# A change to a kernel

A Trainium2 kernel in Tile for eight cores. Each change is traced through the code before it is run; then its result is given, and at the end why.

## The inputs

From the reference program:

~~~python
D_MODEL = 1024
BATCH = 1
SEQ = 1024
DEPTH = 1
SSD_HEADS = 16
SSD_HEAD_DIM = 64
SSD_INNER = SSD_HEADS * SSD_HEAD_DIM
SSD_GROUPS = 2
SSD_STATE = 128
SSD_BC = SSD_GROUPS * SSD_STATE
SSD_CONV = 4
SSD_CONV_DIM = SSD_INNER + 2 * SSD_BC
SSD_CHUNK = 128
DT_MIN = 0.001
DT_MAX = 0.1
ATT_HEADS = 16
ATT_KV_HEADS = 4
ATT_HEAD_DIM = 64
ATT_INNER = ATT_HEADS * ATT_HEAD_DIM
IDX_HEADS = 8
IDX_DIM = 64
TOPK_MAX = 256
Q_BLOCK = 128
MIX_WIDTH = SSD_INNER + ATT_INNER
IN_SPLITS = (SSD_INNER, SSD_CONV_DIM, SSD_HEADS,
             ATT_INNER, ATT_KV_HEADS * ATT_HEAD_DIM, ATT_KV_HEADS * ATT_HEAD_DIM,
             IDX_HEADS * IDX_DIM, IDX_DIM, IDX_HEADS)
D_IN_PROJ = sum(IN_SPLITS)
D_FF = 2816
FFN_CONV = 3
LN_EPS = 1e-5
RMS_EPS = 1e-5
DEEPNORM_ALPHA = (2 * DEPTH) ** 0.25
DEEPNORM_BETA = (8 * DEPTH) ** -0.25
kernel_name = "hymba_ssd_dsa_convffn_deepnorm"
_first_inputs = setup_float32
_narrow_inputs = setup_float32
~~~

The reference program's inputs, by name, type and shape, before any split over the cores:

~~~text
x: bfloat16 [1, 1024, 1024]
w_in: bfloat16 [1, 1024, 4696]
ssd_conv_w: bfloat16 [1, 4, 1536]
ssd_conv_b: bfloat16 [1, 1536]
dt_bias: bfloat16 [1, 16]
a_log: bfloat16 [1, 16]
d_skip: bfloat16 [1, 16]
ssd_norm_g: bfloat16 [1, 1024]
idx_k_norm_g: bfloat16 [1, 64]
idx_k_norm_b: bfloat16 [1, 64]
w_out: bfloat16 [1, 2048, 1024]
ln1_g: bfloat16 [1, 1024]
ln1_b: bfloat16 [1, 1024]
ffn_w_up: bfloat16 [1, 1024, 5632]
ffn_conv_w: bfloat16 [1, 3, 5632]
ffn_conv_b: bfloat16 [1, 5632]
ffn_w_down: bfloat16 [1, 2816, 1024]
ln2_g: bfloat16 [1, 1024]
ln2_b: bfloat16 [1, 1024]
~~~

## The kernel

This version passes the check below.

~~~python
import concourse.bass as bass
from concourse import mybir
from concourse.masks import make_identity
BF = mybir.dt.bfloat16
F32 = mybir.dt.float32
I8 = mybir.dt.int8
I16 = mybir.dt.int16
I32 = mybir.dt.int32
ALU = mybir.AluOpType
ACTF = mybir.ActivationFunctionType
AX = mybir.AxisListType
RG = [list(range(8))]
ALPHA = 2.0 ** 0.25
NEG = -1.0e30
INVIS = -1.875
INVIS_KEY = -0x3FF0
SC_SCALE = 2.0 ** -60
TOPK = 256
MASK8 = -128.0
DMA_DEPTH = 3
def input_shard_spec():
    return {"x": (None, ("core_a", "core_b", "hbm"), None)}
def kernel(tc, ins, outs):
    nc = tc.nc
    V, S, G, PE, SP = nc.vector, nc.scalar, nc.gpsimd, nc.tensor, nc.sync
    out = outs[0]
    x = ins["x"]
    w_in = ins["w_in"][0]
    w_out = ins["w_out"][0]
    w_up = ins["ffn_w_up"][0]
    w_dn = ins["ffn_w_down"][0]
    import contextlib
    es = contextlib.ExitStack()
    with es:
        const = es.enter_context(tc.sbuf_pool(name="const", bufs=1))
        wpool = es.enter_context(tc.sbuf_pool(name="w", bufs=1))
        work = es.enter_context(tc.sbuf_pool(name="work", bufs=1))
        two = es.enter_context(tc.sbuf_pool(name="two", bufs=2))
        psA = es.enter_context(tc.psum_pool(name="psA", bufs=2))
        psB = es.enter_context(tc.psum_pool(name="psB", bufs=2))
        def ps1(shape, dt=F32, tag="ps1"):
            return psA.tile(shape, dt, name=tag, tag=tag)
        def ps2(shape, dt=F32):
            return psB.tile(shape, dt, name="ps2", tag="ps2")
        def wslot(name="wslot"):
            return wpool.tile([128, 8192], BF, name=name, tag="wslot", bufs=8)
        def f4(name):
            return work.tile([128, 1024], F32, name=name, tag="f4", bufs=3)
        def b2(name, dt=BF):
            return work.tile([128, 1024], dt, name=name, tag="b2", bufs=5)
        class Carve:
            def __init__(self, t):
                self.t, self.o = t, 0
            def take(self, n):
                v = self.t[:, self.o:self.o + n]
                self.o += n
                assert self.o <= 8192
                return v
        ident = const.tile([128, 128], BF, name="ident")
        make_identity(nc, ident[:])
        iot = f4("iot")
        G.iota(iot[:], [[1, 1024]], base=0, channel_multiplier=-1, allow_small_or_imprecise_dtypes=True)
        def sync_after(i, trig):
            tc.add_manual_dep(
                i.ins, trig.ins.name,
                mybir.DependencyInfo(mybir.DependencyClass.Sync, mybir.DependencyReason.DATA),
                reason="bandwidth",
            )
        def order(i, prev):
            tc.add_manual_dep(
                i.ins, prev.ins.name,
                mybir.DependencyInfo(mybir.DependencyClass.NoSync, mybir.DependencyReason.DATA),
                reason="order",
            )
        wq_hist = []
        def wload(dst, src):
            i = SP.dma_start(out=dst, in_=src)
            if wq_hist:
                order(i, wq_hist[-1])
            if len(wq_hist) >= DMA_DEPTH:
                sync_after(i, wq_hist[-DMA_DEPTH])
            wq_hist.append(i)
            return i
        def kview(c0, n):
            return w_in[:, c0:c0 + n].rearrange("(k p) c -> p k c", p=128)
        wA = wslot("wA")[:].rearrange("p (k c) -> p k c", c=1024)
        xTall = wslot("xTall")[:].rearrange("p (r f) -> p r f", f=1024)
        wsm = Carve(wslot("wsm"))
        wKW = wsm.take(8 * 72).rearrange("p (k c) -> p k c", c=72)
        wDT = wsm.take(8 * 16).rearrange("p (k c) -> p k c", c=16)
        wBC = wsm.take(8 * 512).rearrange("p (k c) -> p k c", c=512)
        xr = const.tile([128, 1024], BF, name="xr")
        wload(xr[:], x[0])
        wload(wKW, kview(4624, 72))
        wload(wDT, kview(2560, 16))
        SP.dma_start(out=wA[:, :, 512:1024], in_=kview(4112, 512))
        wload(wBC[:, 0:4, :], kview(2048, 512)[:, 0:4, :])
        pid = SP.partition_id()
        pr1 = const.tile([60, 128], BF, name="pr1")
        pr4 = const.tile([24, 128], BF, name="pr4")
        pr2 = const.tile([88, 128], BF, name="pr2")
        pr3 = const.tile([88, 128], BF, name="pr3")
        hb = const.tile([128, 4, 64], BF, name="hb")
        S.dma_start(out=hb[:, 1, :], in_=ins["idx_k_norm_g"][0].partition_broadcast(128))
        S.dma_start(out=hb[:, 2, :], in_=ins["idx_k_norm_b"][0].partition_broadcast(128))
        nhalf = const.tile([128, 1], F32, name="nhalf")
        V.memset(nhalf[:], -0.5)
        warm = work.tile([128, 1], F32, name="warm")
        def preload(func, prevs):
            i = S.activation(warm[:], nhalf[:], func)
            for p in prevs:
                order(i, p)
            return i
        i_pre = preload(ACTF.Exp, [])
        order(S.dma_start(out=pr1[0:48, :], in_=ins["ssd_conv_w"][0].rearrange("j (t p) -> (j t) p", p=128)), i_pre)
        S.dma_start(out=pr1[48:60, :], in_=ins["ssd_conv_b"][0].rearrange("(t p) -> t p", p=128))
        S.dma_start(out=hb[:, 0, 0:16], in_=ins["dt_bias"][0].partition_broadcast(128))
        S.dma_start(out=hb[:, 0, 16:32], in_=ins["a_log"][0].partition_broadcast(128))
        S.dma_start(out=hb[:, 0, 32:48], in_=ins["d_skip"][0].partition_broadcast(128))
        ones1 = const.tile([1, 128], F32, name="ones1")
        V.memset(ones1[:], 1.0)
        onesm = const.tile([128, 128], BF, name="onesm")
        V.memset(onesm[:], 1.0)
        onesf = const.tile([128, 128], F32, name="onesf")
        V.memset(onesf[:], 1.0)
        pidi = const.tile([1, 1], I32, name="pidi")
        vpid = V.partition_id()
        V.store(pidi[:], vpid)
        pidf1 = const.tile([1, 1], F32, name="pidf1")
        V.tensor_copy(pidf1[:], pidi[:])
        p_pid = ps1([128, 1])
        PE.matmul(p_pid[:], ones1[:], pidf1[:], start=True, stop=True)
        pidf = const.tile([128, 1], F32, name="pidf")
        V.tensor_copy(pidf[:], p_pid[:])
        first = const.tile([128, 1], F32, name="first")
        V.tensor_scalar(out=first[:], in0=pidf[:], scalar1=0.5, scalar2=None, op0=ALU.is_ge)
        t128 = const.tile([128, 1], F32, name="t128")
        V.tensor_scalar(out=t128[:], in0=pidf[:], scalar1=128.0, scalar2=None, op0=ALU.mult)
        def rstd(dst, var_ap, scale, eps):
            tmp = work.tile([128, dst.shape[1]], F32, name="rstmp", tag="rstmp%d" % dst.shape[1])
            V.tensor_scalar(out=tmp[:], in0=var_ap, scalar1=scale, scalar2=eps, op0=ALU.mult, op1=ALU.add)
            G.tensor_tensor(out=dst, in0=tmp[:], in1=nhalf[:].to_broadcast([128, dst.shape[1]]), op=ALU.pow)
        def tcols(src, n, name, chained=False):
            p = ps1([128, n], BF)
            i_t = PE.transpose(p[:], src[0:n, :], ident[0:n, 0:n])
            if chained:
                chain(i_t)
            t = const.tile([128, n], F32, name=name)
            S.copy(t[:], p[:])
            return t
        xT = work.tile([128, 1040], BF, name="xT", tag="xt")[:, 0:1024]
        def keep_warm0(n, prev=None):
            p = ps1([128, 512], tag="px")
            for _ in range(n):
                i = PE.matmul(p[:], ident[:], ident[:].unsqueeze(1).to_broadcast([128, 4, 128]), start=True, stop=True)
                if prev is not None:
                    order(i, prev)
            return i
        p_x = ps1([128, 8, 128], BF)
        for k in range(8):
            i_x = PE.transpose(p_x[:, k, :], xr[:, k * 128:(k + 1) * 128], ident[:])
        V.tensor_copy(xT[:, 0:512], p_x[:, 0:4, :].rearrange("p a b -> p (a b)"))
        V.tensor_copy(xT[:, 512:1024], p_x[:, 4:8, :].rearrange("p a b -> p (a b)"))
        def xk(k):
            return xT[:, k * 128:(k + 1) * 128]
        ssd1 = Carve(wslot("ssd1"))
        ssd2 = Carve(wslot("ssd2"))
        LTf = ssd1.take(2048)
        Exf = ssd1.take(2048)
        LT = LTf.rearrange("p (c l) -> p c l", l=128)
        Ex = Exf.rearrange("p (a l) -> p a l", a=2)
        Cpf = ssd1.take(2048)
        Cp = Cpf.rearrange("p (a l) -> p a l", a=2)
        xdt = ssd1.take(1024)
        xw = ssd1.take(1024)
        pre = ssd2.take(1028)
        brow = ssd2.take(1024)
        xrow = ssd2.take(1024)
        incl = ssd2.take(1024).rearrange("p (a d c) -> p a d c", a=2, c=8)
        xTh = ssd2.take(8 * 131).rearrange("p (k f) -> p k f", f=131)
        bco = ssd2.take(4 * 131).rearrange("p (t f) -> p t f", f=131)
        cmask = brow
        cbT = ssd2.take(1024).rearrange("p (c l) -> p c l", l=128)
        G.tensor_copy(xTh[:, :, 3:131], xT.rearrange("p (k f) -> p k f", f=128))
        def allgather(dst, src):
            with tc.collective(replica_groups=RG, shared_outs=[dst], sems=1) as cc:
                (recv,) = cc.sems
                inc = cc.remote_dma_broadcast_einops(dst, src, remote_sem=recv, repeat="R p f -> S p R f")
                cc.wait_inc(recv, inc, acquire=[dst])
                return cc.last_trigger
        def alltoall(dst, src):
            with tc.collective(replica_groups=RG, shared_outs=[dst], sems=1) as cc:
                (recv,) = cc.sems
                inc = cc.remote_dma_broadcast_einops(dst, src, remote_sem=recv, rearrange="R p S f -> S p R f")
                trig = cc.last_trigger
                cc.wait_inc(recv, inc, acquire=[dst])
                return trig
        def exchange(pairs):
            with tc.collective(replica_groups=RG, shared_outs=[d for d, _ in pairs], sems=len(pairs)) as cc:
                incs = [cc.remote_dma_broadcast_einops(d, a, remote_sem=sm, rearrange="R p S f -> S p R f") for (d, a), sm in zip(pairs, cc.sems)]
                for (d, _), n, sm in zip(pairs, incs, cc.sems):
                    cc.wait_inc(sm, n, acquire=[d])
        p_ki = ps1([128, 72])
        for k in range(8):
            i_kim = PE.matmul(p_ki[:], xk(k), wKW[:, k, :], start=(k == 0), stop=(k == 7))
        wi = const.tile([128, 8], F32, name="wi")
        V.tensor_copy(wi[:], p_ki[:, 64:72])
        st = work.tile([128, 6], F32, name="st")
        mv = work.tile([128, 2], F32, name="mv")
        V.bn_stats(st[:], p_ki[:, 0:64])
        V.bn_aggr(mv[:], st[:])
        dsend = const.tile([128, 8, 4], BF, name="dsend")
        drecv = const.tile([128, 8, 4], BF, name="drecv")
        p_dt = ps1([128, 8, 2])
        for k in range(8):
            i_dt = PE.matmul(p_dt[:].rearrange("p s a -> p (s a)"), xk(k), wDT[:, k, :], start=(k == 0), stop=(k == 7))
        i_w = keep_warm0(4, i_dt)
        rki = work.tile([128, 1], F32, name="rki")
        rstd(rki[:], mv[:, 1:2], 1.0, 1e-5)
        V.tensor_copy(dsend[:, :, 0:2], p_dt[:])
        V.tensor_tensor(out=dsend[:, :, 2:4], in0=p_dt[:], in1=dsend[:, :, 0:2], op=ALU.subtract)
        kin = work.tile([128, 64], F32, name="kin")
        V.tensor_scalar(out=kin[:], in0=p_ki[:, 0:64], scalar1=mv[:, 0:1], scalar2=rki[:], op0=ALU.subtract, op1=ALU.mult)
        V.tensor_tensor(out=kin[:], in0=kin[:], in1=hb[:, 1, :], op=ALU.mult)
        ki2 = work.tile([128, 2, 64], BF, name="ki2")
        V.tensor_tensor(out=ki2[:], in0=kin[:].unsqueeze(1).to_broadcast([128, 2, 64]),
                        in1=hb[:, 2, :].unsqueeze(1).to_broadcast([128, 2, 64]), op=ALU.add)
        p_kt = ps1([128, 128], BF)
        i_kt = PE.transpose(p_kt[:], ki2[:].rearrange("p a b -> p (a b)"), ident[:])
        ki_send = const.tile([128, 128], BF, name="ki_send")
        i_ki = V.tensor_copy(ki_send[:], p_kt[:])
        kiT = const.tile([128, 8, 128], BF, name="kiT", tag="t2a")
        early = work.tile([128, 4096], BF, name="early", tag="c8")
        dcv = early[:, 0:2560].rearrange("p (i f) -> p i f", f=128)
        qiz = early[:, 2560:3584].rearrange("p (c h f) -> p c h f", c=4, h=2)
        pc1 = tcols(pr1, 60, "pc1")
        gp = G.partition_id()
        gprev = (gp + 7) % 8
        pcx = const.tile([128, 5], F32, name="pcx")
        G.tensor_copy(pcx[:].unsqueeze(2), pc1[:].rearrange("p (j t) -> p j t", t=12)[:, :, bass.ds(gp, 1)])
        with tc.collective(replica_groups=RG, shared_outs=[xTall, kiT[:], drecv[:]], sems=3) as cc:
            sem_x, sem_k, sem_d = cc.sems
            inc_k = cc.remote_dma_broadcast_einops(kiT[:], ki_send[:], remote_sem=sem_k, repeat="R p f -> S p R f")
            inc_d = cc.remote_dma_broadcast_einops(drecv[:], dsend[:], remote_sem=sem_d, rearrange="R p S f -> S p R f")
            inc_x = cc.remote_dma_broadcast_einops(xTall, xT, remote_sem=sem_x, repeat="R p f -> S p R f")
            trig_x = cc.last_trigger
            cc.wait_inc(sem_k, inc_k, acquire=[kiT[:]])
            cc.wait_inc(sem_d, inc_d, acquire=[drecv[:]])
            for i in list(range(4, 20)) + list(range(4)):
                j, t = i % 4, i // 4
                wcol = pc1[:, j * 12 + 7 + t:j * 12 + 8 + t] if t else pcx[:, j:j + 1]
                i_pool = G.tensor_scalar(out=dcv[:, i, :], in0=ident[:], scalar1=wcol, scalar2=1.0, op0=ALU.mult, op1=ALU.mult)
                order(i_pool, trig_x)
            wait_x = cc.wait_inc(sem_x, inc_x, acquire=[xTall])
            order(wait_x, i_pool)
        order(G.tensor_scalar(out=xTh[:, :, 0:3], in0=xTall[:, bass.ds(gprev, 1), :].rearrange("p o (k f) -> p (o k) f", f=128)[:, :, 125:128],
                              scalar1=first[:], scalar2=1.0, op0=ALU.mult, op1=ALU.mult), wait_x)
        dtx = work.tile([128, 8, 2], F32, name="dtx")
        order(G.tensor_tensor(out=dtx[:], in0=drecv[:, :, 0:2], in1=drecv[:, :, 2:4], op=ALU.add), wait_x)
        G.tensor_tensor(out=dtx[:], in0=dtx[:], in1=hb[:, 0, bass.ds(gp * 2, 2)].unsqueeze(1).to_broadcast([128, 8, 2]), op=ALU.add)
        dtx = dtx[:].rearrange("p c a -> p (c a)")
        dta = work.tile([128, 16], F32, name="dta")
        dtm = work.tile([128, 16], F32, name="dtm")
        alog = work.tile([128, 2], F32, name="alog")
        G.tensor_scalar(out=dta[:], in0=dtx, scalar1=0.0, scalar2=-2.0, op0=ALU.max, op1=ALU.mult)
        G.tensor_tensor(out=dta[:], in0=dta[:], in1=dtx, op=ALU.add)
        order(G.tensor_copy(alog[:], hb[:, 0, bass.ds(gp * 2 + 16, 2)]), wait_x)
        i_pool = G.tensor_scalar(out=dtm[:], in0=dtx, scalar1=0.0, scalar2=1.0, op0=ALU.max, op1=ALU.mult)
        def wslice(c0):
            t = wsm.take(1024).rearrange("p (k c) -> p k c", c=128)
            return t, wload(t, w_in[:, bass.ds(c0, 128)].rearrange("(k p) c -> p k c", p=128))
        V.memset(qiz, 0.0)
        p_qi = ps1([128, 4, 128], tag="px")
        for ct in range(4):
            for k in range(8):
                i_m = PE.matmul(p_qi[:, ct, :], wA[:, k, 512 + ct * 128:640 + ct * 128], xk(k), start=(k == 0), stop=(k == 7))
                if ct == 0 and k == 0:
                    order(i_m, i_kt)
        i_qz = S.copy(qiz[0:64, :, 0, :], p_qi[0:64])
        V.tensor_copy(qiz[64:128, :, 1, :], p_qi[64:128])
        sync_after(wload(wBC[:, 4:8, :], kview(2048, 512)[:, 4:8, :]), i_qz)
        wXS, _ = wslice(1024 + pid * 128)
        wload(wA[:, :, 0:512], kview(3600, 512))
        wQ, _ = wslice(2576 + pid * 128)
        wZ, _ = wslice(pid * 128)
        fcw = ins["ffn_conv_w"][0].rearrange("j (t p) -> (j t) p", p=128)
        SP.dma_start(out=pr4[0:8, :], in_=ins["ln1_g"][0].rearrange("(t p) -> t p", p=128))
        SP.dma_start(out=pr4[8:16, :], in_=ins["ln1_b"][0].rearrange("(t p) -> t p", p=128))
        SP.dma_start(out=pr4[16:24, :], in_=ins["ssd_norm_g"][0].rearrange("(t p) -> t p", p=128))
        SP.dma_start(out=pr2[:], in_=fcw[0:88, :])
        SP.dma_start(out=pr3[0:44, :], in_=fcw[88:132, :])
        SP.dma_start(out=pr3[44:88, :], in_=ins["ffn_conv_b"][0].rearrange("(t p) -> t p", p=128))
        dg = b2("dg")
        for h in range(8):
            order(V.tensor_scalar(out=dg[:, h * 128:(h + 1) * 128], in0=ident[:], scalar1=wi[:, h:h + 1], scalar2=SC_SCALE, op0=ALU.mult, op1=ALU.mult), i_ki)
        order(V.tensor_scalar(out=cmask, in0=iot[:], scalar1=t128[:], scalar2=INVIS, op0=ALU.is_gt, op1=ALU.mult), i_ki)
        tri = const.tile([128, 128], F32, name="tri")
        i_tri = V.tensor_scalar(out=tri[:], in0=iot[:, 0:128], scalar1=0.0, scalar2=None, op0=ALU.is_ge)
        order(i_tri, i_ki)
        mneg = const.tile([128, 128], BF, name="mneg")
        order(V.tensor_scalar(out=mneg[:], in0=iot[:, 0:128], scalar1=0.0, scalar2=NEG, op0=ALU.is_lt, op1=ALU.mult), i_ki)
        sel = const.tile([48, 16], BF, name="sel")
        order(V.tensor_tensor(out=sel[:], in0=ident[0:48, 0:16], in1=ident[0:48, 16:32], op=ALU.add), i_ki)
        V.tensor_tensor(out=sel[:], in0=sel[:], in1=ident[0:48, 32:48], op=ALU.add)
        dD = const.tile([128, 2, 64], BF, name="dD")
        i_dD = V.tensor_tensor(out=dD[:], in0=ident[:].rearrange("p (a d) -> p a d", a=2),
                        in1=hb[:, 0, bass.ds(vpid * 2 + 32, 2)].unsqueeze(2).to_broadcast([128, 2, 64]), op=ALU.mult)
        dd_op = i_dD
        order(V.memset(pre[:, 0:3], 0.0), i_ki)
        bsend = xdt.rearrange("p (g s f) -> p g s f", g=2, f=128)
        csend = xw.rearrange("p (g s f) -> p g s f", g=2, f=128)
        ksend = Cpf[0:64, 0:1024].rearrange("p (s f) -> p s f", f=128)
        vsend = Cpf[:, 1024:1536].rearrange("p (s f) -> p s f", f=64)
        p_sc = ps2([128, 1024])
        kiTf = kiT[:].rearrange("p r f -> p (r f)")
        pe_last = i_m
        rl = {}
        def chain(i):
            nonlocal pe_last
            order(i, pe_last)
            pe_last = i
        i_ra = i_rv = None
        class Chained:
            def matmul(self, *a, **k):
                i = PE.matmul(*a, **k)
                chain(i)
                return i
            def transpose(self, *a, **k):
                i = PE.transpose(*a, **k)
                chain(i)
                return i
        PC = Chained()
        def idx_qk(h, hf):
            nonlocal i_ra, i_rv
            p_s = ps1([128, 512], tag="ps1" if h % 2 else "px")
            chain(PE.matmul(p_s[:], qiz[:, h // 2, h % 2, :], kiTf[:, hf * 512:(hf + 1) * 512], start=True, stop=True))
            rl[h, hf] = two.tile([128, 1024], BF, name="relu", tag="pT" if hf else "pr")
            if hf == 0:
                i_ra = S.activation(rl[h, hf][:, 0:512], p_s[:], ACTF.Relu)
            else:
                i_rv = V.tensor_scalar(out=rl[h, hf][:, 0:512], in0=p_s[:], scalar1=0.0, scalar2=None, op0=ALU.max)
        for h in range(2):
            for hf in range(2):
                idx_qk(h, hf)
        for h in range(8):
            for hf in range(2):
                chain(PE.matmul(p_sc[:, hf * 512:(hf + 1) * 512], dg[:, h * 128:(h + 1) * 128], rl[h, hf][:, 0:512],
                                start=(h == 0), stop=(h == 7), skip_group_check=True))
                if h < 6:
                    idx_qk(h + 2, hf)
        i_sc = pe_last
        scb = b2("scb")
        V.tensor_tensor(out=scb[:], in0=p_sc[:], in1=cmask, op=ALU.add)
        raw = scb[:].bitcast(I16)
        key = b2("key", I16)
        u = f4("u")
        V.tensor_scalar(out=u[:], in0=raw, scalar1=-1.0, scalar2=-32768.0, op0=ALU.mult, op1=ALU.add)
        order(dd_op, V.tensor_tensor(out=key[:], in0=raw, in1=u[:], op=ALU.max))
        ta = work.tile([128, 1], F32, name="ta")
        cnt = work.tile([128, 1], F32, name="cnt")
        inc = work.tile([128, 1], F32, name="inc")
        junk = b2("junk")
        V.memset(ta[:], 0.0)
        with tc.high_priority():
            for b in range(14, -1, -1):
                V.tensor_scalar(out=junk[:], in0=key[:], scalar1=ta[:], scalar2=None, op0=ALU.is_ge, op1=ALU.add, accum_out=cnt[:])
                V.tensor_scalar(out=inc[:], in0=cnt[:], scalar1=TOPK - 0.5, scalar2=float(2 ** b), op0=ALU.is_ge, op1=ALU.mult)
                V.scalar_tensor_tensor(out=ta[:], in0=inc[:], scalar=-float(2 ** (b - 1)) if b > 0 else -1.0, in1=ta[:], op0=ALU.add, op1=ALU.add)
            need = work.tile([128, 1], F32, name="need")
            nv = work.tile([128, 1], F32, name="nv")
            eq = b2("eq")
            cum = b2("cum", I16)
            k2 = b2("k2", I16)
            V.tensor_scalar(out=junk[:], in0=key[:], scalar1=ta[:], scalar2=None, op0=ALU.is_gt, op1=ALU.add, accum_out=cnt[:])
            V.tensor_scalar(out=nv[:], in0=ta[:], scalar1=INVIS_KEY + 0.5, scalar2=None, op0=ALU.is_ge)
            V.tensor_scalar(out=need[:], in0=cnt[:], scalar1=-1.0, scalar2=float(TOPK), op0=ALU.mult, op1=ALU.add)
            V.tensor_tensor(out=need[:], in0=need[:], in1=nv[:], op=ALU.mult)
            V.tensor_scalar(out=eq[:], in0=key[:], scalar1=ta[:], scalar2=None, op0=ALU.is_equal)
            V.tensor_tensor_scan(out=cum[:], data0=eq[:], data1=eq[:], initial=0.0, op0=ALU.add, op1=ALU.bypass)
            V.scalar_tensor_tensor(out=k2[:], in0=cum[:], scalar=need[:], in1=key[:], op0=ALU.is_le, op1=ALU.add)
            mb = const.tile([128, 1024], I8, name="mb")
            i_mb = V.tensor_scalar(out=mb[:], in0=k2[:], scalar1=ta[:], scalar2=MASK8, op0=ALU.is_le, op1=ALU.mult)
        xbcT = work.tile([128, 3, 1024], BF, name="xbcT", tag="t6")
        for bi in range(2):
            p_bc = ps1([128, 2, 131], tag="px" if bi else "ps1")
            for g in range(2):
                for k in range(8):
                    PC.matmul(p_bc[:, g, :], wBC[:, k, bi * 256 + g * 128:bi * 256 + (g + 1) * 128], xTh[:, k, :], start=(k == 0), stop=(k == 7))
            S.copy(bco[:, bi * 2:bi * 2 + 2, :], p_bc[:])
        order(S.activation(dta[:], dta[:], ACTF.Exp), i_ra)
        ea_log = work.tile([128, 2], F32, name="ea_log")
        i_m = S.activation(ea_log[:], alog[:], ACTF.Exp)
        order(i_m, i_ra)
        i_ln = S.activation(dta[:], dta[:], ACTF.Ln, bias=1.0)
        order(i_ln, i_m)
        dt = work.tile([128, 16], F32, name="dt")
        G.tensor_tensor(out=dt[:], in0=dtm[:], in1=dta[:], op=ALU.add)
        dtA = work.tile([128, 16], F32, name="dtA")
        G.tensor_tensor(out=dtA[:].rearrange("p (c a) -> p c a", a=2), in0=dt[:].rearrange("p (c a) -> p c a", a=2),
                        in1=ea_log[:].unsqueeze(1).to_broadcast([128, 8, 2]), op=ALU.mult)
        lnd = work.tile([128, 16], F32, name="lnd")
        G.tensor_scalar(out=lnd[:], in0=dt[:], scalar1=1e-30, scalar2=1.0, op0=ALU.max, op1=ALU.mult)
        i_ln = S.activation(lnd[:], lnd[:], ACTF.Ln)
        i_pre = preload(ACTF.Silu, [i_ln])
        def project(w, hf):
            p = ps1([128, 512])
            for k in range(8):
                PC.matmul(p[:], w[:, k, :], xTall[:, hf * 4:(hf + 1) * 4, k * 128:(k + 1) * 128], start=(k == 0), stop=(k == 7))
            return p
        def proj_xs(hf):
            p = project(wXS, hf)
            S.copy(pre[:, 3 + hf * 512:3 + (hf + 1) * 512], p[:])
        p_a = ps2([128, 2, 16])
        PC.matmul(p_a[:, 0, :], tri[:], dtA[:], start=True, stop=True)
        PC.matmul(p_a[:, 1, :], onesf[:], dtA[:], start=True, stop=True)
        acs = work.tile([128, 16], F32, name="acs")
        nacs = work.tile([128, 16], F32, name="nacs")
        V.tensor_copy(nacs[:], p_a[:, 0, :])
        dte = work.tile([128, 16], F32, name="dte")
        V.tensor_tensor(out=dte[:], in0=nacs[:], in1=p_a[:, 1, :], op=ALU.subtract)
        G.tensor_scalar(out=acs[:], in0=nacs[:], scalar1=-1.0, scalar2=1.0, op0=ALU.mult, op1=ALU.mult)
        acs3 = work.tile([128, 48], BF, name="acs3")
        rem = work.tile([128, 16], F32, name="rem")
        G.tensor_copy(acs3[:, 0:16], acs[:])
        G.tensor_tensor(out=rem[:], in0=acs[:], in1=acs3[:, 0:16], op=ALU.subtract)
        G.tensor_copy(acs3[:, 16:32], rem[:])
        G.tensor_tensor(out=acs3[:, 32:48], in0=rem[:], in1=acs3[:, 16:32], op=ALU.subtract)
        nacs2 = work.tile([128, 16], F32, name="nacs2")
        G.tensor_tensor(out=nacs2[:], in0=nacs[:], in1=lnd[:], op=ALU.add)
        proj_xs(0)
        for bi, dst in enumerate((bsend, csend)):
            p_cv = ps1([128, 2, 128], tag="px" if bi else "ps1")
            for g in range(2):
                t = bi * 2 + g
                for j in range(4):
                    PC.matmul(p_cv[:, g, :], dcv[:, 4 + t * 4 + j, :], bco[:, t, j:j + 128], start=(j == 0), stop=(j == 3))
            for g in range(2):
                t = bi * 2 + g
                i_bcs = S.activation(dst[:, g], p_cv[:, g, :].unsqueeze(1).to_broadcast([128, 4, 128]), ACTF.Silu, bias=pc1[:, 56 + t:57 + t])
                order(i_bcs, i_pre)
        acsT = work.tile([48, 128], BF, name="acsT")
        p_at = ps1([48, 128], BF, tag="px")
        PC.transpose(p_at[:], acs3[:], ident[:])
        V.tensor_copy(acsT[:], p_at[:])
        proj_xs(1)
        p_c0 = ps2([128, 1024])
        for hf in range(2):
            for j in range(4):
                PC.matmul(p_c0[:, hf * 512:(hf + 1) * 512], dcv[:, j, :], pre[:, j + hf * 512:j + hf * 512 + 512], start=(j == 0), stop=(j == 3))
        i_sx = S.activation(xbcT[:, 0, :], p_c0[:], ACTF.Silu, bias=pcx[:, 4:5])
        order(i_sx, i_bcs)
        order(S.activation(dte[:], dte[:], ACTF.Exp), i_sx)
        dtw = work.tile([128, 16], F32, name="dtw")
        G.tensor_tensor(out=dtw[:], in0=dte[:], in1=dt[:], op=ALU.mult)
        dec = work.tile([128, 16], F32, name="dec")
        order(S.activation(dec[:], p_a[:, 1, :], ACTF.Exp, scale=-1.0), i_sx)
        G.memset(dec[:, 0:2], 0.0)
        dec8 = f4("dec8")
        G.tensor_copy(dec8[:].rearrange("p (a d c) -> p a d c", a=2, c=8),
                      dec[:].rearrange("p (c a) -> p a c", a=2).unsqueeze(2).to_broadcast([128, 2, 64, 8]))
        qT = const.tile([128, 1024], BF, name="qT")
        def proj_q(hf):
            p = project(wQ, hf)
            S.activation(qT[:, hf * 512:(hf + 1) * 512], p[:], ACTF.Copy, scale=2.0 ** -64)
        exps = []
        def exps_c(a):
            for c4 in range(2):
                p_e = ps1([128, 4, 128], tag="px")
                for cc in range(4):
                    ca = (c4 * 4 + cc) * 2 + a
                    PC.matmul(p_e[:, cc, :], sel[:, ca:ca + 1].to_broadcast([48, 128]), acsT[:], start=True, stop=True)
                exps.append(S.activation(Ex[:, a, c4 * 512:(c4 + 1) * 512], p_e[:].rearrange("p a b -> p (a b)"), ACTF.Exp))
        def exps_l(q4):
            p_l = ps1([128, 4, 128], tag="px")
            PC.matmul(p_l[:], ident[:], mneg[:].unsqueeze(1).to_broadcast([128, 4, 128]), start=True, stop=False, skip_group_check=True)
            for hh in range(4):
                PC.matmul(p_l[:, hh, :], sel[:, q4 * 4 + hh:q4 * 4 + hh + 1].to_broadcast([48, 128]), acsT[:], start=False, stop=True, skip_group_check=True)
            for hh in range(4):
                h = q4 * 4 + hh
                exps.append(S.activation(LT[:, h, :], p_l[:, hh, :], ACTF.Exp, bias=nacs2[:, h:h + 1]))
        def rows(dst, t):
            p_t = ps1([128, 8, 128], BF, tag="px")
            for c in range(8):
                PC.transpose(p_t[:, c, :], xbcT[:, t, c * 128:(c + 1) * 128], ident[:])
            S.copy(dst, p_t[:].rearrange("p a b -> p (a b)"))
        def cb_rows(c4):
            p_cb = ps1([128, 4, 128], tag="px")
            for cc in range(4):
                sl = slice((c4 * 4 + cc) * 128, (c4 * 4 + cc + 1) * 128)
                PC.matmul(p_cb[:, cc, :], xbcT[:, 1, sl], xbcT[:, 2, sl], start=True, stop=True)
            S.copy(cbT[:, c4 * 4:(c4 + 1) * 4, :], p_cb[:])
        LT4 = LT.rearrange("p (c a) l -> p c a l", a=2)
        exps_c(0)
        zs = const.tile([128, 1024], BF, name="zs", tag="t2b")
        p_z = ps2([128, 1024])
        def proj_z(hf):
            for k in range(8):
                PC.matmul(p_z[:, hf * 512:(hf + 1) * 512], wZ[:, k, :], xTall[:, hf * 4:(hf + 1) * 4, k * 128:(k + 1) * 128], start=(k == 0), stop=(k == 7))
        proj_z(0)
        rows(xrow, 0)
        exps_c(1)
        proj_z(1)
        exps_l(0)
        exps_l(1)
        p_k = ps1([128, 2, 128])
        for t in range(2):
            for k in range(8):
                PC.matmul(p_k[:, t, :], wA[:, k, t * 128:(t + 1) * 128], xk(k), start=(k == 0), stop=(k == 7))
        for t in range(2):
            for hh in range(2):
                S.copy(ksend[:, t * 4 + hh * 2:t * 4 + hh * 2 + 2, :], p_k[hh * 64:(hh + 1) * 64, t, :].unsqueeze(1).to_broadcast([64, 2, 128]))
        p_v = ps1([128, 4, 64], tag="px")
        for k in range(8):
            PC.matmul(p_v[:].rearrange("p a b -> p (a b)"), xk(k), wA[:, k, 256:512], start=(k == 0), stop=(k == 7))
        S.copy(vsend.rearrange("p (n s) f -> p n s f", s=2), p_v[:].unsqueeze(2).to_broadcast([128, 4, 2, 64]))
        kT = const.tile([128, 2, 1024], BF, name="kT")
        order(G.memset(kT[64:128, 0, :], 0.0), i_pool)
        order(G.memset(kT[0:64, 1, :], 0.0), i_pool)
        Vt = const.tile([128, 8, 66], BF, name="Vt")
        V.memset(Vt[:, :, 64:65], 1.0)
        exchange([(xbcT[:, 1, :].rearrange("p (r f) -> p r f", f=128), bsend.rearrange("p g s f -> p (g s) f")), (xbcT[:, 2, :].rearrange("p (r f) -> p r f", f=128), csend.rearrange("p g s f -> p (g s) f")), (kT[0:64, 0, :].rearrange("p (r f) -> p r f", f=128), ksend), (Vt[:, :, 0:64], vsend)])
        i_kt1 = V.tensor_copy(kT[64:128, 1, :], kT[0:64, 0, :])
        order(i_kt1, i_mb)
        proj_q(0)
        exps_l(2)
        exps_l(3)
        proj_q(1)
        tz = f4("tz")
        S.activation(tz[:], p_z[:], ACTF.Tanh, scale=0.5)
        order(V.scalar_tensor_tensor(out=zs[:], in0=tz[:], scalar=1.0, in1=p_z[:], op0=ALU.add, op1=ALU.mult), i_mb)
        cb_rows(0)
        cb_rows(1)
        rows(brow, 1)
        pc4 = tcols(pr4, 24, "pc4", True)
        pc2 = tcols(pr2, 88, "pc2", True)
        pc3 = tcols(pr3, 88, "pc3", True)
        G.tensor_tensor(out=xw.rearrange("p (h d) -> p h d", d=64), in0=xrow.rearrange("p (h d) -> p h d", d=64),
                        in1=dtw[:].unsqueeze(2).to_broadcast([128, 16, 64]), op=ALU.mult)
        for a in range(2):
            G.tensor_tensor(out=Cp[:, a, :], in0=Ex[:, a, :], in1=xbcT[:, 2, :], op=ALU.mult)
        for a in range(2):
            order(V.tensor_tensor(out=LT4[:, :, a, :], in0=LT4[:, :, a, :], in1=cbT, op=ALU.mult), i_kt1)
        for a in range(2):
            p_st = ps1([128, 64, 8], tag="px")
            for c in range(8):
                PC.matmul(p_st[:, :, c], brow[:, c * 128:(c + 1) * 128], xw[:, c * 128 + a * 64:c * 128 + (a + 1) * 64], start=True, stop=True)
            i_m = V.tensor_tensor_scan(out=incl[:, a].rearrange("p d c -> p (d c)"), data0=dec8[:, a * 512:(a + 1) * 512],
                                       data1=p_st[:].rearrange("p d c -> p (d c)"), initial=0.0, op0=ALU.mult, op1=ALU.add)
            order(i_m, i_mb)
        mall = work.tile([128, 8, 1024], I8, name="mall", tag="c8")
        trig_m = allgather(mall[:], mb[:])
        wO = []
        for c in range(2):
            t = wslot()[:].rearrange("p (k c) -> p k c", c=1024)
            for k in range(0, 8, 2):
                wload(t[:, k:k + 2, :], w_out[(c * 8 + k) * 128:(c * 8 + k + 2) * 128, :].rearrange("(k p) c -> p k c", p=128))
            wO.append(t)
        wU, wD = [], []
        def load_up(c):
            nt = 4 if c < 5 else 2
            t = wslot()[:].rearrange("p (k f) -> p k f", f=1024)
            tv = t[:, :, 0:2 * nt * 128].rearrange("p k (b f) -> p k b f", b=2)
            src = w_up.rearrange("(k p) (b f) -> k p b f", p=128, b=2)
            for k in range(8):
                wload(tv[:, k], src[k, :, :, c * 512:c * 512 + nt * 128])
            wU.append(tv)
        def load_dn(c):
            n = 8 if c < 2 else 6
            t = wslot()[:].rearrange("p (k f) -> p k f", f=1024)
            for k in range(0, n, 2):
                wload(t[:, k:k + 2, :], w_dn[(c * 8 + k) * 128:(c * 8 + k + 2) * 128, :].rearrange("(k p) c -> p k c", p=128))
            wD.append(t)
        load_up(0)
        sync_after(wq_hist[-4], trig_m)
        load_up(1)
        load_up(2)
        load_dn(0)
        load_up(3)
        load_up(4)
        rsum = work.tile([128, 16], F32, name="rsum")
        nmax = work.tile([128, 16], F32, name="nmax")
        yaT = work.tile([128, 8, 128], BF, name="yaT", tag="ys")
        items = [(j, a) for j in (2, 7, 3, 6, 4, 5, 1, 0) for a in range(2)]
        yall = two.tile([128, 8, 2, 64], BF, name="yall", tag="pr")
        a_m, a_s, a_t, a_y, a_p, a_ps = {}, {}, {}, {}, {}, {}
        def att_scores(i):
            j, a = items[i]
            n = 128 * (j + 1)
            p_s = a_ps[i] = ps2([128, 1024])
            for h0 in range(0, n, 512):
                h1 = min(n, h0 + 512)
                PC.matmul(p_s[:, h0:h1], qT[:, j * 128:(j + 1) * 128], kT[:, a, h0:h1], start=True, stop=True)
        def att_exp(i):
            j, a = items[i]
            n = 128 * (j + 1)
            p_s = a_ps.pop(i)
            c = slice(j * 2 + a, j * 2 + a + 1)
            sm = f4("sm")
            a_m[i] = V.tensor_tensor_reduce(out=sm[:, 0:n], in0=p_s[:, 0:n], in1=mall[:, j, 0:n], scale=-(2.0 ** 61), scalar=3.0e38,
                                   op0=ALU.add, op1=ALU.min, accum_out=nmax[:, c])
            pr = sm[:].bitcast(BF)
            S.activation(pr[:, 0:n], sm[:, 0:n], ACTF.Exp, bias=nmax[:, c], scale=-1.0)
            a_s[i] = pr
        def att_transpose(i):
            j, a = items[i]
            pr = a_s.pop(i)
            p_pt = ps1([128, 8, 128], BF, tag="px")
            for t in range(j + 1):
                PC.transpose(p_pt[:, t, :], pr[:, t * 128:(t + 1) * 128], ident[:])
            pT = two.tile([128, 8, 128], BF, name="pT", tag="pT")
            if a == 0:
                V.tensor_copy(pT[:, 0:j + 1, :], p_pt[:, 0:j + 1, :])
            else:
                S.copy(pT[:, 0:j + 1, :], p_pt[:, 0:j + 1, :])
            a_t[i] = pT
        def att_values(i):
            j, a = items[i]
            pT = a_t.pop(i)
            if a == 0:
                a_p[0] = ps1([128, 2, 66])
            p_y = a_p[0]
            for t in range(j + 1):
                PC.matmul(p_y[:, a, 0:65], pT[:, t, :], Vt[:, t, 0:65], start=(t == 0), stop=(t == j))
            if a == 1:
                V.reciprocal(rsum[:, j * 2:j * 2 + 2], p_y[:, :, 64])
                V.tensor_tensor(out=yall[:, j], in0=p_y[:, :, 0:64], in1=rsum[:, j * 2:j * 2 + 2].unsqueeze(2).to_broadcast([128, 2, 64]), op=ALU.mult)
        def att_out(j0, j1):
            p_yt = ps1([128, 8, 128], BF)
            for j in range(j0, j1):
                PC.transpose(p_yt[:, j, :], yall[:, j].rearrange("p a d -> p (a d)"), ident[:])
            return S.copy(yaT[:, j0:j1, :], p_yt[:, j0:j1, :])
        n_it = len(items)
        for i in range(2):
            att_scores(i)
            att_exp(i)
        ysend = work.tile([128, 1024], BF, name="ysend", tag="ys")
        def gated_y(hf):
            p_y = ps1([128, 512])
            PC.matmul(p_y[:], dD[:].rearrange("p a d -> p (a d)"), xbcT[:, 0, hf * 512:(hf + 1) * 512], start=True, stop=False, skip_group_check=True)
            for cc in range(4):
                c = hf * 4 + cc
                sl = slice(cc * 128, (cc + 1) * 128)
                for a in range(2):
                    ps = slice(a * 64, (a + 1) * 64)
                    PC.matmul(p_y[ps, sl], xrow[:, c * 128 + a * 64:c * 128 + (a + 1) * 64], LT[:, c * 2 + a, :], start=False, stop=True, skip_group_check=True)
                    if c:
                        PC.matmul(p_y[ps, sl], incl[:, a, :, c - 1], Cp[:, a, c * 128:(c + 1) * 128], start=False, stop=True, skip_group_check=True)
            i_ys = V.scalar_tensor_tensor(out=ysend[:, hf * 512:(hf + 1) * 512], in0=p_y[:], scalar=0.5, in1=zs[:, hf * 512:(hf + 1) * 512], op0=ALU.mult, op1=ALU.mult)
            order(i_ys, a_m[1])
        def att_step(i):
            if i + 2 < n_it:
                att_scores(i + 2)
            if 0 <= i - 1 < n_it:
                att_transpose(i - 1)
            if i + 2 < n_it:
                att_exp(i + 2)
            if 0 <= i - 2 < n_it:
                att_values(i - 2)
            if i == n_it - 1:
                att_out(2, 8)
        gated_y(0)
        att_step(0)
        gated_y(1)
        att_step(1)
        yrS = const.tile([128, 8, 128], BF, name="yrS", tag="t2a")
        alltoall(yrS[:], ysend[:].rearrange("p (s f) -> p s f", s=8))
        sq = b2("sq")
        G.tensor_tensor(out=sq[:], in0=yrS[:].rearrange("p r f -> p (r f)"), in1=yrS[:].rearrange("p r f -> p (r f)"), op=ALU.mult)
        gT = b2("gT")
        G.tensor_tensor(out=gT[:].rearrange("p (r f) -> p r f", r=8), in0=yrS[:], in1=pc4[:, 16:24].unsqueeze(2).to_broadcast([128, 8, 128]), op=ALU.mult)
        rgb = work.tile([128, 2, 128], F32, name="rgb")
        def ssd_norm():
            p_q = ps1([128, 258])
            for g in range(2):
                for t in range(4):
                    PC.matmul(p_q[:, 256 + g:257 + g], sq[:, (g * 4 + t) * 128:(g * 4 + t + 1) * 128], onesm[:, 0:1], start=(t == 0), stop=(t == 3))
            rg = work.tile([128, 2], F32, name="rg")
            rg2 = work.tile([128, 4], BF, name="rg2")
            rstd(rg[:], p_q[:, 256:258], 1.0 / 512, 1e-5)
            G.tensor_copy(rg2[:, 0:2], rg[:])
            G.tensor_tensor(out=rg2[:, 2:4], in0=rg[:], in1=rg2[:, 0:2], op=ALU.subtract)
            return p_q, rg2
        def ssd_scale(p_q, rg2):
            for g in range(2):
                for h in range(2):
                    PC.matmul(p_q[:, g * 128:(g + 1) * 128], rg2[:, h * 2 + g:h * 2 + g + 1].to_broadcast([128, 128]), ident[:], start=(h == 0), stop=(h == 1))
            S.copy(rgb[:], p_q[:, 0:256].rearrange("p (g f) -> p g f", g=2))
            G.tensor_tensor(out=gT[:].rearrange("p (g r f) -> p g r f", g=2, f=128), in0=gT[:].rearrange("p (g r f) -> p g r f", g=2, f=128),
                            in1=rgb[:].unsqueeze(2).to_broadcast([128, 2, 4, 128]), op=ALU.mult)
        p_m = []
        def ssd_out(n):
            for _ in range(n):
                hf, t = divmod(o_n[0], 8)
                if t == 0:
                    p_m.append(ps2([128, 512]))
                PC.matmul(p_m[hf][:], gT[:, t * 128:(t + 1) * 128], wO[0][:, t, hf * 512:(hf + 1) * 512], start=(t == 0), stop=False, skip_group_check=True)
                o_n[0] += 1
        o_n = [0]
        for i in range(2, n_it + 2):
            att_step(i)
            if i == 6:
                p_qr = ssd_norm()
            if i in (16, 17):
                ssd_out(2)
            if i == 7:
                ssd_scale(*p_qr)
        preload(ACTF.Silu, [att_out(0, 2)])
        def keep_warm(n):
            p = ps1([128, 512])
            for _ in range(n):
                PC.matmul(p[:], ident[:], wO[1][:, 0, 0:512], start=True, stop=True)
        ssd_out(16 - o_n[0])
        yrA = const.tile([128, 8, 128], BF, name="yrA", tag="t2b")
        trig_a = alltoall(yrA[:], yaT[:])
        load_dn(1)
        sync_after(wq_hist[-4], trig_a)
        load_up(5)
        load_dn(2)
        lnb = work.tile([128, 4, 1024], BF, name="lnb", tag="c8")
        for i, nm in enumerate(("ln1_g", "ln1_b", "ln2_g", "ln2_b")):
            wload(lnb[:, i, :], ins[nm][0].partition_broadcast(128))
        r1 = work.tile([128, 1024], F32, name="r1", tag="r1")
        st2 = work.tile([128, 2, 6], F32, name="st2")
        mv2 = work.tile([128, 2], F32, name="mv2")
        for hf in range(2):
            sl = slice(hf * 512, (hf + 1) * 512)
            for t in range(8):
                PC.matmul(p_m[hf][:], yrA[:, t, :], wO[1][:, t, sl], start=False, stop=(t == 7), skip_group_check=True)
            V.scalar_tensor_tensor(out=r1[:, sl], in0=xr[:, sl], scalar=ALPHA, in1=p_m[hf][:], op0=ALU.mult, op1=ALU.add)
            V.bn_stats(st2[:, hf, :], r1[:, sl])
        V.bn_aggr(mv2[:], st2[:].rearrange("p a b -> p (a b)"))
        rs1 = work.tile([128, 1], F32, name="rs1")
        rstd(rs1[:], mv2[:, 1:2], 1.0, 1e-5)
        zn = b2("zn")
        for hf in range(2):
            sl = slice(hf * 512, (hf + 1) * 512)
            V.tensor_scalar(out=zn[:, sl], in0=r1[:, sl], scalar1=mv2[:, 0:1], scalar2=rs1[:], op0=ALU.subtract, op1=ALU.mult)
        keep_warm(12)
        hT = work.tile([128, 8, 130], BF, name="hT", tag="xt")
        for hf in range(2):
            p_ht = ps1([128, 4, 128], BF, tag="px" if hf else "ps1")
            for tt in range(4):
                t = hf * 4 + tt
                PC.transpose(p_ht[:, tt, :], zn[:, t * 128:(t + 1) * 128], ident[:])
            for tt in range(4):
                t = hf * 4 + tt
                if hf:
                    V.tensor_scalar(out=hT[:, t, 2:130], in0=p_ht[:, tt, :], scalar1=pc4[:, t:t + 1], scalar2=pc4[:, 8 + t:9 + t], op0=ALU.mult, op1=ALU.add)
                else:
                    i_hT = S.activation(hT[:, t, 2:130], p_ht[:, tt, :], ACTF.Identity, scale=pc4[:, t:t + 1], bias=pc4[:, 8 + t:9 + t])
        hsend = work.tile([128, 16], BF, name="hsend")
        V.tensor_copy(hsend[:].rearrange("p (a b) -> p a b", b=2), hT[:, :, 128:130])
        hall = work.tile([128, 8, 16], BF, name="hall")
        allgather(hall[:], hsend[:])
        prevcore = (vpid + 7) % 8
        V.tensor_scalar(out=hT[:, :, 0:2], in0=hall[:, bass.ds(prevcore, 1), :].rearrange("p o (a b) -> p (o a) b", b=2),
                        scalar1=first[:], scalar2=None, op0=ALU.mult)
        hrow = f4("hrow")
        r2 = r1
        aT = work.tile([128, 22, 128], BF, name="aT", tag="t6")
        p_f = [ps2([128, 512]) for _ in range(2)]
        def cw(j, t):
            i = j * 44 + t
            return pc2[:, i:i + 1] if i < 88 else pc3[:, i - 88:i - 87]
        def down(i, hf):
            PE.matmul(p_f[hf][:], aT[:, i, :], wD[i // 8][:, i % 8, hf * 512:(hf + 1) * 512], start=(i == 0), stop=(i == 21))
        p_us = {}
        def conv_gate(i):
            p_u = p_us[i]
            ub = two.tile([128, 2, 128], F32, name="ub", tag="ub")
            for bb in range(2):
                t = bb * 22 + i
                S.activation(ub[:, bb, :], p_u[:, bb, 2:130], ACTF.Identity, scale=cw(2, t), bias=pc3[:, 44 + t:45 + t])
                V.scalar_tensor_tensor(out=ub[:, bb, :], in0=p_u[:, bb, 1:129], scalar=cw(1, t), in1=ub[:, bb, :], op0=ALU.mult, op1=ALU.add)
                V.scalar_tensor_tensor(out=ub[:, bb, :], in0=p_u[:, bb, 0:128], scalar=cw(0, t), in1=ub[:, bb, :], op0=ALU.mult, op1=ALU.add)
            sg = two.tile([128, 128], F32, name="sg", tag="sg")
            S.activation(sg[:], ub[:, 0, :], ACTF.Silu)
            i_a = G.tensor_tensor(out=aT[:, i, :], in0=sg[:], in1=ub[:, 1, :], op=ALU.mult)
            if 10 <= i < 18:
                n, q = divmod(i - 10, 4)
                sl = slice(q * 256, (q + 1) * 256)
                i_h = G.tensor_tensor(out=hrow[:, sl], in0=hrow[:, sl] if n else zn[:, sl], in1=lnb[:, n, sl], op=ALU.add if n else ALU.mult)
                order(i_h, i_a)
        for i in range(22):
            p_u = ps1([128, 2, 130], tag="px" if i % 2 else "ps1")
            for bb in range(2):
                for k in range(8):
                    if i < 2:
                        PE.matmul(p_u[:, bb, 2:130], wU[i // 4][:, k, bb, (i % 4) * 128:(i % 4 + 1) * 128], hT[:, k, 2:130], start=(k == 0), stop=(k == 7))
                        continue
                    PE.matmul(p_u[:, bb, :], wU[i // 4][:, k, bb, (i % 4) * 128:(i % 4 + 1) * 128], hT[:, k, :], start=(k == 0), stop=(k == 7))
            p_us[i] = p_u
            if i == 0:
                continue
            if i == 1:
                for ii in range(2):
                    for bb in range(2):
                        for k in range(8):
                            PE.matmul(p_us[ii][:, bb, 0:2], wU[0][:, k, bb, ii * 128:(ii + 1) * 128], hT[:, k, 0:2], start=(k == 0), stop=(k == 7))
                conv_gate(0)
            conv_gate(i)
            if i >= 4:
                down(i - 4, 0)
                down(i - 4, 1)
        for i in range(18, 22):
            for hf in range(2):
                down(i, hf)
        st3 = work.tile([128, 2, 6], F32, name="st3")
        mv3 = work.tile([128, 2], F32, name="mv3")
        for hf in range(2):
            sl = slice(hf * 512, (hf + 1) * 512)
            V.scalar_tensor_tensor(out=r2[:, sl], in0=hrow[:, sl], scalar=ALPHA, in1=p_f[hf][:], op0=ALU.mult, op1=ALU.add)
            V.bn_stats(st3[:, hf, :], r2[:, sl])
        V.bn_aggr(mv3[:], st3[:].rearrange("p a b -> p (a b)"))
        rs2 = work.tile([128, 1], F32, name="rs2")
        rstd(rs2[:], mv3[:, 1:2], 1.0, 1e-5)
        zo = b2("zo")
        for hf in range(2):
            sl = slice(hf * 512, (hf + 1) * 512)
            V.scalar_tensor_tensor(out=r2[:, sl], in0=r2[:, sl], scalar=mv3[:, 0:1], in1=lnb[:, 2, sl], op0=ALU.subtract, op1=ALU.mult)
        for hf in range(2):
            sl = slice(hf * 512, (hf + 1) * 512)
            V.scalar_tensor_tensor(out=zo[:, sl], in0=r2[:, sl], scalar=rs2[:], in1=lnb[:, 3, sl], op0=ALU.mult, op1=ALU.add)
        every = wslot()[:].rearrange("p (r f) -> p r f", r=8)
        allgather(every, zo[:])
        SP.dma_start(out=out[0].rearrange("(r p) f -> p r f", r=8), in_=every)
~~~

## The check

Each version is built for the chip and then run in the instruction-level simulator with its race detector on. The run must end, and the outputs must be finite and agree with the reference within bounds. A version can fail by a data race, a semaphore race, a deadlock, NaN or inf, wrong values, a read of memory that it has not written, or a refusal by the build. The simulator fills memory that was never written with NaN and refuses most reads of bytes that still belong to an earlier tile. Tile gives a tile its slot at its first write; tiles of one tag take their slots in the order in which the code first writes them, while other ready work may be reordered; a deadlock over slots is found when the kernel is built.

## Change 1, to the kernel above

~~~diff
--- before.py
+++ after.py
@@ -1,5 +1,6 @@
 import concourse.bass as bass
 from concourse import mybir
+from concourse.libnrt import PhysicalAddress, get_dma_mask_from_physical, logical_to_physical_core_id
 from concourse.masks import make_identity
 BF = mybir.dt.bfloat16
 F32 = mybir.dt.float32
@@ -821,6 +822,16 @@
         for hf in range(2):
             sl = slice(hf * 512, (hf + 1) * 512)
             V.scalar_tensor_tensor(out=zo[:, sl], in0=r2[:, sl], scalar=rs2[:], in1=lnb[:, 3, sl], op0=ALU.mult, op1=ALU.add)
-        every = wslot()[:].rearrange("p (r f) -> p r f", r=8)
-        allgather(every, zo[:])
-        SP.dma_start(out=out[0].rearrange("(r p) f -> p r f", r=8), in_=every)
+        every = wslot()[:].rearrange("p (h r f) -> p h r f", h=2, r=8)
+        with tc.collective(replica_groups=RG, shared_outs=[every], sems=2) as cc:
+            for arm in tc.SwitchCoreId([mybir.EngineType.Pool], n=256):
+                rank = arm.logical % 8
+                root = PhysicalAddress.from_phys(logical_to_physical_core_id(arm.logical - rank, arm.node_id_4, trn_type="TRN2"))
+                mask = get_dma_mask_from_physical(arm.pa.phys, root.phys)
+                for hf in range(2):
+                    cc.remote_dma(every[:, hf, rank, :], zo[:, hf * 512:(hf + 1) * 512], remote_sem=cc.sems[hf], pid=root.pnc, routing_id=root.rid, dma_engine_mask=mask)
+                    if rank == 0:
+                        cc.wait_inc(cc.sems[hf], 8 * bin(mask).count("1"), acquire=[every[:, hf]])
+        with tc.If(pid == 0):
+          for hf in range(2):
+            SP.dma_start(out=out[0, :, hf * 512:(hf + 1) * 512].rearrange("(r p) f -> p r f", r=8), in_=every[:, hf])
~~~

### Trace

1. The diff, in order.
   - Import hunk: adds `PhysicalAddress`, `get_dma_mask_from_physical`, `logical_to_physical_core_id`. No buffer.
   - `every`: same `wslot()` tile (tag `wslot`, 8 slots, [128, 8192] BF), now viewed as `p (h r f)` with h=2, r=8.
   - `allgather(every, zo[:])` is replaced by one collective with two semaphores. It has a `SwitchCoreId` on Pool with 256 arms, two `cc.remote_dma` per arm, and two `wait_inc` in arms with rank 0.
   - The store becomes two SP DMAs, one per column half, inside `tc.If(pid == 0)`.

2. Names. `logical_to_physical_core_id`, `PhysicalAddress.from_phys` and `get_dma_mask_from_physical` are imported before use. `pid` is `SP.partition_id()`, taken near the top and used later in `wslice(1024 + pid * 128)`. It is an SP value, and both instructions under the new `If` are SP DMAs, so the branch has its operand on the engine that needs it.

3. Shapes. Is the view sound? 8192 / (2·8) = 512, so `every` is [128, 2, 8, 512].
   - First trip, rank 0, hf 0: destination elements 0..511, source `zo[:, 0:512]`.
   - Middle trip, rank 3, hf 1: destination starts at 4096 + 3·512 = 5632 and ends at 6144, source `zo[:, 512:1024]`.
   - Last trip, rank 7, hf 1: 4096 + 3584 = 7680 to 8192, the exact end.

   The sixteen blocks are disjoint and cover the tile. Each is 128 partitions by 512 BF on both sides, with the partition in dim 0. No bound is crossed and no two senders overlap.

4. Output indices. `out[0, :, 0:512]` rearranged `(r p) f -> p r f` is [128, 8, 512], and `every[:, 0]` is [128, 8, 512]. Row r·128 + p receives rank r's partition p, the same placement as before, where `zo` of core r held its 128 rows. The second half takes columns 512..1023. On core 0 all 1024×1024 elements are written, with no dtype change beyond what the old store had.

5. The slot. Tile count and tag are unchanged, so the SBUF total does not move. Who still owns the bytes? The `wslot` tiles are wA, xTall, wsm, ssd1, ssd2, wO×2, wU and wD, then `every`. There are 5 + 2 + 6 + 3 = 16 earlier tiles, so `every` is the 17th and reuses the slot of an earlier weight tile. A remote write into core 0 before core 0 released that tile would be a race. `shared_outs=[every]` names the whole tile at entry, as `allgather` did with its `dst`, and each core enters the collective outside the switch. The readiness handshake therefore covers both halves. The handshake's body is not printed, and nothing in the hunk narrows what it is told.

6. Source side. Both `zo` halves are written by V in the loop just above. The sends are issued in the Pool arm and read `zo[:, hf * 512:(hf + 1) * 512]`, so the write-to-read dependency is visible. Nothing writes `zo` afterwards, so an unfinished send cannot be overtaken by a later tile of tag `b2`.

7. Semaphore count. The wait on core 0 is `8 * bin(mask).count("1")` for each half. Eight senders, core 0 included, issue one `remote_dma` each on `cc.sems[hf]`. If every mask has m bits and each engine in the mask posts one increment, the total is 8m, the waited value. The Trainium skill's DMA page says each participating engine's last descriptor is a strongly ordered +1 and that only the full count means the data landed. Here the wait is for the full sum, so no subset of arrivals can satisfy it early.
   - Could masks differ in population between ranks? `mask` in rank 0's arm is computed from the root to itself. If other ranks had fewer bits the sum would fall short and core 0 would hang; if more, the wait would pass early. The function body is left out, so this stays a residual risk.

8. Semaphore separation. Could half 1's increments meet half 0's wait? `cc.sems[0]` and `cc.sems[1]` are distinct and `sems=2` allocates both. On cores 1..7 no increment arrives, because all destinations use `pid=root.pnc` and `routing_id=root.rid`. No `wait_inc` is needed there, and none is issued.

9. Deadlock inside the arm. Rank 0's order is: send half 0, wait half 0, send half 1, wait half 1. The first wait needs half 0 from the other seven, whose arms contain no `wait_inc`. Core 0's second send being delayed blocks nobody else. No cycle forms.

10. Read after arrival. Core 0's SP stores read `every[:, hf]`, and the arm with rank 0 holds `acquire=[every[:, hf]]`. That acquire is traced on Pool inside the switch, and the SP DMA comes after it in the code on the same tile, so SP waits on the switch. On cores 1..7 `every` has stale or unwritten bytes. Do they read it? `tc.If(pid == 0)` skips both stores. `arm.logical % 8 == 0` and `pid == 0` select the same core, since `pid` runs 0..7 (`first` is `pidf >= 0.5`, and `gprev = (gp + 7) % 8`).

11. Output on cores 1..7. Previously every core stored the whole `out`; now only core 0 does. If `out` of each core were compared, seven would hold unwritten DRAM. The printed code shows `input_shard_spec` only and no output layout, so which copy is compared is not shown. Eight full stores of identical data fit either reading.

12. Engine legality. The remote sends belong to Pool, and the final stores are plain bf16 to `out` on SP with no new cast. Transposing DMAs, which the Trainium skill's hang page says to keep apart from remote writes, are absent throughout.

13. Weighing. No race, shape error or wait cycle follows from the printed lines. The riskiest new access is core 0's SP read of `every[:, hf]`. It is closed by the per-half `wait_inc` for the full eight-sender sum and by the `pid == 0` guard. Residual risks are unequal mask populations (a hang) and a comparison of the other cores' unwritten `out` (NaN). The forecast is a pass, held with moderate confidence.

Verdict before the run: it passes the check (chance of passing: 60 in 100).

### Result

The version deadlocked.

~~~text
concourse.bass_interp.DeadlockException: Deadlock detected!
 Core 0 deadlocked waiting for Sem104 (collective_3_88), sem=112 is_ge 144 in instruction I-6266
 Core 0 deadlocked waiting for Sem97 (barrier_Pool_Activation_PE_DVE_SP_release), sem=0 is_ge 1 in instruction I-5097
~~~

## Trying a fix

Step 7 names this fault. Core 0's wait on Sem104 stands at 112 of 144, 32 short: likely 16 from earlier use, 128 announced as `8 * bin(mask).count("1")`, 96 arrived. Rank 0's mask was multiplied; the eight senders' own masks must be summed.

~~~diff
--- before.py
+++ after.py
@@ -829,8 +829,12 @@
                 root = PhysicalAddress.from_phys(logical_to_physical_core_id(arm.logical - rank, arm.node_id_4, trn_type="TRN2"))
                 mask = get_dma_mask_from_physical(arm.pa.phys, root.phys)
+                total = 0
+                for r in range(8):
+                    peer = PhysicalAddress.from_phys(logical_to_physical_core_id(arm.logical - rank + r, arm.node_id_4, trn_type="TRN2"))
+                    total += bin(get_dma_mask_from_physical(peer.phys, root.phys)).count("1")
                 for hf in range(2):
                     cc.remote_dma(every[:, hf, rank, :], zo[:, hf * 512:(hf + 1) * 512], remote_sem=cc.sems[hf], pid=root.pnc, routing_id=root.rid, dma_engine_mask=mask)
                     if rank == 0:
-                        cc.wait_inc(cc.sems[hf], 8 * bin(mask).count("1"), acquire=[every[:, hf]])
+                        cc.wait_inc(cc.sems[hf], total, acquire=[every[:, hf]])
         with tc.If(pid == 0):
           for hf in range(2):
~~~

`total` adds the population of the mask that each of the eight senders passes, with the same argument order, so both halves wait for what is sent. This should turn 144 into 112 in the message. No buffer, send or slot changes. The risks are an increment rule in `remote_dma` other than one per mask bit, and a comparison of `out` on cores 1 to 7, which the deadlock would have hidden. Both seem less likely than a pass. Chance of passing: 80 in 100.

The patched version passed the check.

The run confirms that a total summed over the eight senders' masks is met and that nothing else fails; it was not run on a chip. It does not confirm the split into 16, 128 and 96, which the text above marks only as likely. The patch cures the fault, adds no order and gives up no part of the change. The printed code shows no other place to mend.

## Why change 1 failed

A count given to `cc.wait_inc` must be one that the senders really post, and here each sender posts by its own mask; by the tools' rule the call by default only declares that count. Before the change, `allgather` passed on the `inc` that `remote_dma_broadcast_einops` returned, so no line had to work it out.

The Trainium skill's page on debugging hangs names unsatisfiable semaphore waits as a cause of hangs, so a chip that computes these same unequal masks would hang too (not run).

The trace in hindsight. Step 7 asked the deciding question, "Could masks differ in population between ranks?", and then left it as "a residual risk". It had already assumed that every mask has m bits. The risk was visible: the call passes `arm.pa.phys`, which changes with the arm, while the announced total reads one arm's mask, and no printed line says that the populations are equal. Step 13 should have ranked this above the pass. Its "full eight-sender sum", like "the full sum" in step 7, is not what the code announced.

Step 9 is also false. It let rank 0 wait for half 0 before sending half 1, but `cc.wait_inc` executes nothing there by default and holds neither send. Step 10's "SP waits on the switch" should be that SP's read waits for the announced count.

Step 11 feared unwritten `out` on cores 1..7. The patched version keeps `tc.If(pid == 0)`, and the check did not object.

To carry over. When a collective's sends use a DMA mask computed per sender, the announced total must equal what all the senders post: here, with one send each per semaphore, the sum of their mask bits. Eight times the bits of the receiver's own mask is right only where it equals that sum.
